# A change to a kernel

A Trainium2 kernel in raw Bass. Each change is traced through the code before it is run; then its result is given, and at the end why.

## The inputs

From the reference program:

~~~python
D_MODEL = 1024
BATCH = 1
SEQ = 256
DEPTH = 2
MEM_LEN = 256
HEAD_DIM = 64
ROPE_THETA = 500000.0
ROPE_DIM = HEAD_DIM // 4
NORM_EPS = 1e-5
POOL_WINDOWS = (2, 4, 8, 16)
POOL_GROUPS = 4
POOL_GROUP_DIM = D_MODEL // 16
POOL_DIM = POOL_GROUPS * POOL_GROUP_DIM
MOBA_HEADS = (D_MODEL - POOL_DIM) // HEAD_DIM
MOBA_DIM = MOBA_HEADS * HEAD_DIM
MOBA_BLOCK = 256
MOBA_TOPK = 3
MOBA_QC = 16
AB_IN = POOL_DIM + 3 * MOBA_DIM
NSA_HEADS = D_MODEL // HEAD_DIM
NSA_GROUPS = 4
NSA_HPG = NSA_HEADS // NSA_GROUPS
NSA_KV_DIM = NSA_GROUPS * HEAD_DIM
CMP_LEN = 32
CMP_STRIDE = 16
CMP_HIDDEN = 4 * HEAD_DIM
SLC_BLOCK = 64
SLC_TOPN = 16
WINDOW = 512
NSA_QC = 32
FORCE_SCORE = 1e4
C_IN = NSA_HEADS * HEAD_DIM + 6 * NSA_KV_DIM + 3 * NSA_HEADS
XA_HEADS = 4
XA_DIM = XA_HEADS * HEAD_DIM
D_FF = 2816
N_EXPERTS = 8
TOP_K = 2
D_FF_EXPERT = 3584
N_EVEN = (DEPTH + 1) // 2
N_ODD = DEPTH // 2
kernel_name = 'hybrid_pool_moba_nsa_moe_decoder'
~~~

The reference program's inputs, by name, type and shape:

~~~text
x: float32 [1, 256, 1024]
mem: float32 [1, 256, 1024]
positions: int32 [256]
norm_g: float32 [2, 3, 1024]
mem_g: float32 [1024]
final_g: float32 [1024]
w_in_ab: float32 [1, 1024, 2560]
pool_w: float32 [1, 4, 64, 64]
pool_scale: float32 [1, 256]
w_out_ab: float32 [1, 1024, 1024]
ffn_w_gate: float32 [1, 1024, 2816]
ffn_w_up: float32 [1, 1024, 2816]
ffn_w_down: float32 [1, 2816, 1024]
w_in_c: float32 [1, 1024, 2608]
cmp_pe_k: float32 [1, 32, 64]
cmp_pe_v: float32 [1, 32, 64]
cmp_k_w1: float32 [1, 2048, 256]
cmp_k_w2: float32 [1, 256, 64]
cmp_v_w1: float32 [1, 2048, 256]
cmp_v_w2: float32 [1, 256, 64]
w_out_c: float32 [1, 1024, 1024]
router_w: float32 [1, 1024, 8]
moe_w_gate: float32 [1, 8, 1024, 3584]
moe_w_up: float32 [1, 8, 1024, 3584]
moe_w_down: float32 [1, 8, 3584, 1024]
xa_wq: float32 [2, 1024, 256]
xa_wkv: float32 [2, 1024, 512]
xa_wo: float32 [2, 256, 1024]
~~~

## The kernel

This version passes the check below. Parts that the changes do not touch are left out, as marked.

~~~python
import math
from contextlib import ExitStack, contextmanager
import numpy as np
import concourse.bass as bass
from concourse import mybir
F32 = mybir.dt.float32
F32R = mybir.dt.float32r
BF16 = mybir.dt.bfloat16
I32 = mybir.dt.int32
U32 = mybir.dt.uint32
ALU = mybir.AluOpType
ACT = mybir.ActivationFunctionType
AX = mybir.AxisListType.X
P = 128
D = 1024
S = 256
TT = S // P
KD = D // P
DH = 64
# ... lines 20 to 29 left out
NCMP = (S - CMP_LEN) // CMP_STRIDE + 1
# ... lines 31 to 36 left out
NE = 8
# ... lines 38 to 42 left out
PARTS = 4
# ... lines 44 to 61 left out
class Tally:
    def __init__(self):
        self.n, self.i, self.per = {}, None, {}
    def value(self, sem):
        n = self.n.get(sem.name, 0)
        per = self.per.get(sem.name, 0)
        return n if self.i is None or not per else self.i * per + n
    def next(self, sem, k=1):
        self.n[sem.name] = self.n.get(sem.name, 0) + k
        return self.value(sem)
    @contextmanager
    def loop(self, eng, start, count, per):
        before = dict(self.n)
# ... lines 75 to 90 left out
def build(nc, x, mem, positions, norm_g, mem_g, final_g, w_in_ab, pool_w, pool_scale, w_out_ab,
# ... lines 92 to 95 left out
    with ctx:
        def sb(name, shape, dt=F32):
            return ctx.enter_context(nc.sbuf_tensor(name, shape, dt))
        def sem(name):
            return ctx.enter_context(nc.semaphore(name))
        ring = sb("ring", [P, RING, SLOT])
        xs = sb("xs", [P, TT, D])
# ... lines 103 to 105 left out
        hT_lo = sb("hT_lo", [P, KD, S], F32R)
        ident = sb("ident", [P, P])
        identb = sb("identb", [P, P], BF16)
        causal = sb("causal", [P, P], BF16)
        cmask = sb("cmask", [P, TT, 4, NCMP])
# ... lines 111 to 120 stand in the diff
        pscale = small[:, 7 * KD:7 * KD + 2]
        pe_kv = small[:, 7 * KD + 2:NROWS].rearrange("p (v j) -> p v j", v=2)
        pw = sb("pw", [P, 2, DH])
        w2 = sb("w2", [P, 2, 2, DH])
        rw = sb("rw", [P, KD, NE])
# ... lines 126 to 138 left out
        rstd = sb("rstd", [P, TT])
# ... lines 140 to 143 left out
        coef = sb("coef", [P, 8])
        sg = sb("sg", [P, TT, 48])
# ... lines 146 to 156 stand in the diff
        most = sb("most", [P, 2])
        rounds = sb("rounds", [P, 1], I32)
# ... lines 159 to 161 left out
        turned_x = ExitStack()
        hT = turned_x.enter_context(nc.sbuf_tensor("hT", [P, KD, S], F32))
# ... lines 164 to 170 stand in the diff
        sc = first_kv[:, 0:480].rearrange("p (t h n) -> p t h n", t=TT, h=16)
        ec = first_kv[:, 480:960].rearrange("p (t h n) -> p t h n", t=TT, h=16)
# ... lines 173 to 187 left out
        moe_g, fin_g = flat_band[:, 0:D], flat_band[:, D:2 * D]
# ... lines 189 to 197 left out
        X = flat_band[:, :].rearrange("p (v f g n j) -> p v f g n j", v=2, f=2, g=GROUPS, n=16)
# ... lines 199 to 215 left out
        x_hi = sb("x_hi", [P, KD, P], F32R)
        x_lo = sb("x_lo", [P, KD, P], F32R)
        a_hi = sb("a_hi", [P, 4, P], F32R)
# ... lines 219 to 224 stand in the diff
        rows_in = h[:, 0, :]
        token_rows = nc.dram_tensor("token_rows", (S, D), F32).ap()
        ps = ctx.enter_context(nc.psum_tensor("ps", [P, 8, 512], F32))
# ... lines 228 to 232 left out
        first_weights = [sem(f"first_weights_{q}") for q in range(PARTS)]
        weights_used = sem("weights_used")
        act_turn_full, act_turn_done = sem("act_turn_full"), sem("act_turn_done")
        dve_turn_full, dve_turn_done = sem("dve_turn_full"), sem("dve_turn_done")
        scores_ready, nmax_ready, probs_ready = sem("scores_ready"), sem("nmax_ready"), sem("probs_ready")
# ... lines 238 to 243 left out
        dve_step, act_step = sem("dve_step"), sem("act_step")
        squared, rms_ready, rstd_ready = sem("squared"), sem("rms_ready"), sem("rstd_ready")
# ... lines 246 to 251 left out
        rT_ready = [sem("rT_ready_act"), sem("rT_ready_dve")]
        h_ready = sem("h_ready")
        angles_ready, tables_ready = sem("angles_ready"), sem("tables_ready")
        gains_loaded = sem("gains_loaded")
# ... lines 256 to 264 left out
        x_hi_ready, x_lo_ready = sem("x_hi_ready"), sem("x_lo_ready")
# ... lines 266 to 268 left out
        f_part_used = sem("f_part_used")
        ffn_added = sem("ffn_added")
# ... lines 271 to 276 stand in the diff
        rows_asked = sem("rows_asked")
        scattered, added = sem("scattered"), sem("added")
# ... lines 279 to 282 left out
        def rows(w, r0, k):
            return w[bass.ds(r0, k * P), :].rearrange("(k p) n -> p k n", p=P)
# ... lines 285 to 297 left out
        FFN_FIRST = len(HEAD_UNITS)
        FFN_LOOP = FFN_FIRST + 1
        FFN_LAST = FFN_LOOP + 4
        MID_FIRST = FFN_LAST + 1
        MOE_FIRST = MID_FIRST + len(MID_UNITS)
        LAST = ESTEPS - 1
        FIRST_ORDER = [("g", 0), ("u", 0)]
        for s in range(1, ESTEPS):
            FIRST_ORDER += [("g", s), ("u", s), ("d", s - 1)]
        LOOP_ORDER = FIRST_ORDER[:2] + [("d", LAST)] + FIRST_ORDER[2:]
# ... lines 308 to 311 left out
        FIRST_PARTS = PARTS * len(FIRST_ORDER)
# ... lines 313 to 361 left out
        def _(sp):
# ... lines 363 to 392 left out
            sp.dma_start(xs[:, :, :], x[0].rearrange("(t p) d -> p t d", p=P)).then_inc(x_loaded, 16)
# ... lines 394 to 411 left out
            def ring_free(unit):
                if unit < RING:
                    sp.wait_ge(weights_used, t.value(weights_used) + unit - RING + 2)
                else:
                    sp.wait_ge(lo_ready, t.value(lo_ready) - PARTS * (RING - 1))
# ... lines 417 to 430 left out
            sp.wait_ge(routed, 1)
            n_more = sp.value_load(rounds[0:1, 0:1], min_val=NE - 1, max_val=2 * NE - 1)
# ... lines 433 to 444 left out
        def _(pool):
            steps = [0]
            def step(ins):
                ins.then_inc(pool_step, 1)
                steps[0] += 1
                pool.wait_ge(pool_step, steps[0])
# ... lines 451 to 453 left out
            step(pool.affine_select(out=ident[:, :], in_=zeros[:, 0:P], compare_op=ALU.not_equal, fill=1.0,
                                    base=0, pattern=[[-1, P]], channel_multiplier=1))
# ... lines 456 to 461 left out
            step(pool.affine_select(out=identb[:, :], in_=zeros[:, 0:P], compare_op=ALU.not_equal, fill=1.0,
                                    base=0, pattern=[[-1, P]], channel_multiplier=1))
            step(pool.affine_select(out=causal[:, :], in_=zeros[:, 0:P], compare_op=ALU.is_ge, fill=-BIG,
                                    base=0, pattern=[[-1, P]], channel_multiplier=1))
            for hd in range(4):
                step(pool.affine_select(out=cmask[:, :, hd, :], in_=zeros[:, 0:TT * NCMP].rearrange("p (t n) -> p t n", t=TT),
                                        compare_op=ALU.is_ge, fill=-BIG, base=-(CMP_LEN - 1),
                                        pattern=[[P, TT], [-CMP_STRIDE, NCMP]], channel_multiplier=1))
            step(pool.memset(of_head[:, :], 1.0))
            step(pool.affine_select(out=of_head[:, :], in_=of_head[:, :], compare_op=ALU.is_ge, fill=0.0,
                                    base=0, pattern=[[-NCMP, 8]], channel_multiplier=1))
            step(pool.affine_select(out=of_head[:, :], in_=of_head[:, :], compare_op=ALU.is_ge, fill=0.0,
                                    base=NCMP - 1, pattern=[[NCMP, 8]], channel_multiplier=-1))
# ... lines 475 to 481 stand in the diff
                for tt in range(TT):
                    step(pool.tensor_scalar(band[:, g, tt, 0:16], counts[:, :], 1.0 / w, None, ALU.max))
                step(pool.affine_select(out=band[:, g, :, :], in_=band[:, g, :, :], compare_op=ALU.is_ge, fill=0.0,
                                        base=0, pattern=[[-P, TT], [1, S]], channel_multiplier=-1))
                step(pool.affine_select(out=band[:, g, :, :], in_=band[:, g, :, :], compare_op=ALU.is_ge, fill=0.0,
                                        base=w - 1, pattern=[[P, TT], [-1, S]], channel_multiplier=1))
            for g in range(4):
                for tt in range(TT):
                    step(pool.tensor_tensor(band[:, g, tt, tt * P:(tt + 1) * P], band[:, g, tt, tt * P:(tt + 1) * P],
                                            ident[:, :], ALU.subtract))
            pool.nop().then_inc(consts_ready, 1)
            pool.wait_ge(pv_done, 2 * (MOBA_UNITS + 1 + 2 + 8))
            pool.dma_start(moe_g, norm_g[1, 2].partition_broadcast(P)).then_inc(gains_loaded, 16)
            pool.dma_start(fin_g, final_g.partition_broadcast(P)).then_inc(gains_loaded, 16)
            t = Tally()
            def fetch():
# ... lines 498 to 509 stand in the diff
        def _(pe):
            t = Tally()
            def clear():
                for full, done in ((act_turn_full, act_turn_done), (dve_turn_full, dve_turn_done), (pv_full, pv_done)):
                    if t.value(full):
                        pe.wait_ge(done, t.value(full))
# ... lines 516 to 531 left out
            def turn_half(of, half, stands=None, follows=True):
                if stands is not None:
                    stands()
                if follows:
                    turned_stand()
                clear()
                for j in range(2):
                    for n in range(2):
                        for tt in range(TT):
                            k = 4 * half + 2 * j + n
                            mm = pe.transpose(ps[:, 4 + j, (n * TT + tt) * P:(n * TT + tt + 1) * P],
                                              of[:, tt, k * P:(k + 1) * P], ident[:, :])
                    mm.then_inc(xT_full, 1)
                    t.next(xT_full)
# ... lines 546 to 548 left out
            def x_stands():
# ... lines 550 to 577 left out
            def project(n, fresh=None, needs=None, after={}, between=None):
                each = PART // n if n >= P else KD
                b = [acc(tt) for tt in range(TT)]
                for q, ks in enumerate([range(k, min(k + each, KD)) for k in range(0, KD, each)]):
                    if fresh is not None:
                        pe.wait_ge(hT_lo_ready, fresh + ks[-1] // 2 + 1)
# ... lines 584 to 591 left out
            def turned_q(fresh):
                b = [acc(pr) for pr in range(2)]
                for q in range(2):
# ... lines 595 to 597 left out
                    for k in range(4 * q, 4 * q + 4):
                        if k % 2 == 0:
                            pe.wait_ge(hT_lo_ready, fresh + k // 2 + 1)
# ... lines 601 to 667 left out
            def scores(q_of, k_of, is_causal):
# ... lines 669 to 762 left out
            def pool_weights():
                pe.wait_ge(pooled_ready, 1)
                for pr in range(2):
                    for j in range(2):
                        half = slice(j * DH, (j + 1) * DH)
# ... lines 768 to 806 left out
            fresh = t.value(xT_full)
            project(512, after={1: lambda: turn_half(xs, 0, x_before)})
            cross(0, fresh)
            fresh = t.value(xT_full) - 2
# ... lines 811 to 858 left out
            fresh = t.value(xT_full)
# ... lines 860 to 895 left out
            def compressed():
# ... lines 897 to 906 left out
                mm.then_inc(dve_turn_full, 1)
                t.next(dve_turn_full)
            def cmp_scores():
# ... lines 910 to 917 left out
                mm.then_inc(dve_turn_full, 1)
# ... lines 919 to 949 left out
            pe.wait_ge(dve_turn_done, t.value(dve_turn_full))
# ... lines 951 to 974 left out
            pe.wait_ge(dve_turn_done, k1)
# ... lines 976 to 996 left out
            pe.wait_ge(probs_ready, 2 * scores.k)
# ... lines 998 to 1000 left out
            fresh = t.value(xT_full)
# ... lines 1002 to 1039 stand in the diff
                    mm = pe.matmul(ps[:, 7, S:S + 1], sel[:, tt, :], token[:, tt:tt + 1], start=(tt == 0), stop=(tt == TT - 1))
                mm.then_inc(row_of_full, 1)
            def turn_rows():
                pe.wait_ge(rows_landed, t.next(rows_landed, 16))
                for k in range(KD):
                    mm = pe.transpose(ps[:, 2 + k // 4, (k % 4) * P:(k % 4 + 1) * P], rows_in[:, k * P:(k + 1) * P], ident[:, :])
                mm.then_inc(gathered, 1)
# ... lines 1047 to 1060 left out
            def part(terms, bnks, first_, last):
# ... lines 1062 to 1064 left out
                for (hi, lo, at), bnk in zip(terms, bnks):
                    w_h = w_hi[:, st, at:at + 512]
                    pe.matmul(ps[:, bnk, :], hi, w_h, start=first_ and (bnk != part.open), stop=False, skip_group_check=True)
                    part.open = bnk
                    pe.matmul(ps[:, bnk, :], lo, w_h, start=False, stop=False, skip_group_check=True)
                pe.wait_ge(lo_ready, t.value(lo_ready))
                for (hi, lo, at), bnk in zip(terms, bnks):
                    mm = pe.matmul(ps[:, bnk, :], hi, w_lo[:, st, at:at + 512], start=False, stop=last, skip_group_check=True)
# ... lines 1073 to 1080 stand in the diff
            def e_down(first_, last):
                for q in range(PARTS):
                    part.open = None
                    part([(a_hi[:, q, :], a_lo[:, q, :], c * 512) for c in range(2)], (0, 1), first_ and q == 0,
                         last and q == PARTS - 1)
            def e_turn():
                pe.wait_ge(e_act_ready, t.next(e_act_ready))
                for kc in range(4):
# ... lines 1089 to 1101 stand in the diff
                    if s or not first_:
                        pe.wait_ge(a_hi_ready, t.value(e_turned))
                        pe.wait_ge(a_lo_ready, t.value(e_turned))
                        if s == 1 and not first_:
                            pe.wait_ge(out_hi_ready, t.next(out_hi_ready))
                            pe.wait_ge(out_lo_ready, t.next(out_lo_ready))
                        e_down(s == 1, s == 0)
                    e_turn()
                    if s in (2, 3) and not first_:
                        if s == 2:
                            pe.wait_ge(selT_ready, t.value(selT_full))
                        else:
# ... lines 1114 to 1126 stand in the diff
                expert(False)
            pe.wait_ge(a_hi_ready, t.value(e_turned))
# ... lines 1129 to 1136 left out
        def _(sc_):
            t = Tally()
            def step(ins):
                ins.then_inc(act_step, 1)
                sc_.wait_ge(act_step, t.next(act_step))
            def turned_block(dst, n=512, rows_=P, scale=1.0):
                sc_.wait_ge(act_turn_full, t.next(act_turn_full))
                sc_.activation(dst, ps[0:rows_, 4, 0:n], ACT.Copy, scale=scale).then_inc(act_turn_done, 1)
# ... lines 1145 to 1147 left out
            def high(slot, q, width=PART):
# ... lines 1149 to 1151 left out
                sc_.activation(f_w_hi[:, high.k % F_STAGES, 0:width], ring[:, slot % RING, q * PART:q * PART + width],
                               ACT.Copy).then_inc(f_hi_ready, 1)
# ... lines 1154 to 1161 left out
            def turn_half(gain, half):
                for j in range(2):
                    pair_in(gain, 4 * half + 2 * j, 4 + j)
            def squares(c, of=xs, into=ss):
                if c:
                    sc_.wait_ge(squared, t.value(squared))
                for tt in range(TT):
                    half = of[:, tt, c * 512:(c + 1) * 512]
# ... lines 1170 to 1186 left out
            def exps(a, buf, is_causal, between=None, scale=None):
                for tt in range(TT):
# ... lines 1189 to 1193 left out
                    for c in range(4):
                        ins = sc_.activation(pr[:, c, :], ps[:, 2 * tt + c // 2, c % 2 * keys:(c % 2 + 1) * keys], ACT.Exp,
                                             bias=nmax[:, a % 2, 4 * tt + c:4 * tt + c + 1],
                                             scale=1.0 if scale is None else scale[:, tt:tt + 1])
                    ins.then_inc(probs_ready, 1)
# ... lines 1199 to 1202 left out
            def y_high(ks):
                sc_.wait_ge(xT_full, t.next(xT_full))
                sc_.activation(hT_hi[:, ks, :], ps[:, 5, :].rearrange("p (k s) -> p k s", k=2), ACT.Copy).then_inc(hT_hi_ready, 1)
            def k_stands(layer):
                sc_.wait_ge(act_turn_full, t.next(act_turn_full))
                sc_.activation(x_kT[layer], ps[:, 4, :].rearrange("p (j s) -> p j s", j=2), ACT.Copy, scale=SCALE).then_inc(act_turn_done, 1)
            def cross(layer, slot, then=None):
# ... lines 1210 to 1222 left out
                sc_.activation(x_qT[:, 0, :], ps[:, (c - 1) % 2, 0:S], ACT.Copy).then_inc(acc_free[0], 1)
                sc_.activation(first_table[:, :], half_pi[:, :], ACT.Exp)
                high(slot + 1, 1)
                sc_.wait_ge(rstd_ready, t.next(rstd_ready))
# ... lines 1227 to 1348 left out
            def silus(s):
                for tt in range(TT):
                    sc_.activation(sgate[:, tt * FSTEP:(tt + 1) * FSTEP], ps[:, bank_of(s) + tt, 0:FSTEP], ACT.Silu,
                                   scale=rstd[:, tt:tt + 1]).then_inc(silu_ready, 1)
# ... lines 1353 to 1365 left out
            sc_.wait_ge(rstd_ready, t.next(rstd_ready))
# ... lines 1367 to 1459 left out
            for half in range(2):
                sc_.wait_ge(xT_full, t.value(xT_full) + 1)
                t.next(xT_full, 2)
                for n in range(2):
                    k = 4 * half + n
                    ins = sc_.activation(hT[:, k, :], ps[:, 4, n * S:(n + 1) * S], ACT.Copy, scale=gT[:, 5, k:k + 1])
                ins.then_inc(rT_ready[0], 1)
                squares(half)
# ... lines 1468 to 1475 stand in the diff
                        sc_.wait_ge(weights_ready[slot], t.next(weights_ready[slot], 16))
                    n = t.value(hi_ready)
                    if not isinstance(n, int) or n >= STAGES:
                        sc_.wait_ge(part_used, n - STAGES + 1)
                    sc_.activation(w_hi[:, high_e.k % STAGES, :], raw(slot, q), ACT.Copy).then_inc(hi_ready, 1)
# ... lines 1481 to 1483 left out
            def save_x():
                sc_.wait_ge(gathered, t.next(gathered))
                sc_.activation(x_hi[:, :, :].rearrange("p (b a) c -> p b (a c)", b=2), ps[:, 2:4, :], ACT.Copy).then_inc(x_hi_ready, 1)
            def save_down():
                sc_.activation(out_hi[:, :].rearrange("p (c n) -> p c n", c=2), ps[:, 0:2, :], ACT.Copy).then_inc(out_hi_ready, 1)
            def e_save_turned():
                sc_.wait_ge(e_turned, t.next(e_turned))
                sc_.activation(a_hi[:, :, :].rearrange("p a b -> p (a b)"), ps[:, 6, :], ACT.Copy).then_inc(a_hi_ready, 1)
            def expert(slots, first_):
                for s in range(ESTEPS):
# ... lines 1494 to 1496 left out
                    if s == 1 and not first_:
                        sc_.wait_ge(part_used, t.value(hi_ready) - PARTS)
                        save_down()
                    if s == 5:
                        sc_.wait_ge(selT_full, t.next(selT_full))
                        sc_.activation(selT[:, :], ps[:, 7, 0:S], ACT.Copy).then_inc(selT_ready, 1)
                    high_e(slots["u", s])
                    sc_.wait_ge(part_used, t.value(hi_ready) - PARTS)
                    sc_.activation(e_gate[:, :], ps[:, 4, :], ACT.Silu).then_inc(e_silu_ready, 1)
                    if s or not first_:
# ... lines 1507 to 1514 stand in the diff
            high_e(END_SLOT)
            sc_.wait_ge(part_used, t.value(hi_ready))
            save_down()
            for tt in range(TT):
                sc_.wait_ge(last_added, tt + 1)
                sc_.activation(h[:, tt, :], xs[:, tt, :], ACT.Square, scale=D ** -0.5, accum_out=ss[:, 0, tt:tt + 1]).then_inc(squared, 1)
# ... lines 1521 to 1523 left out
        def _(ve):
            t = Tally()
            def step(ins):
                ins.then_inc(dve_step, 1)
                ve.wait_ge(dve_step, t.next(dve_step))
            def turned_block(dst, n=512, scale=None):
                ve.wait_ge(dve_turn_full, t.next(dve_turn_full))
# ... lines 1531 to 1534 left out
                ins.then_inc(dve_turn_done, 1)
            def low(slot, q, width=PART):
# ... lines 1537 to 1540 left out
                ve.tensor_tensor(f_w_lo[:, st, 0:width], ring[:, slot % RING, q * PART:q * PART + width],
                                 f_w_hi[:, st, 0:width].bitcast(F32), ALU.subtract).then_inc(f_lo_ready, 1)
# ... lines 1543 to 1551 left out
            def turn_half(gain, half):
                for j in range(2):
                    pair_in(gain, 4 * half + 2 * j, 4 + j)
            def root(into=rstd):
                ve.wait_ge(rms_ready, t.next(rms_ready))
                ve.reciprocal(into[:, :], rms[:, :]).then_inc(rstd_ready, 1)
                ve.wait_ge(rstd_ready, t.next(rstd_ready))
# ... lines 1559 to 1568 left out
            def add_x(tt, c, full, n):
                part = xs[:, tt, c * 512:(c + 1) * 512]
                ve.tensor_tensor(part, ps[:, acc(tt, full, n), :], part, ALU.add).then_inc(acc_free[tt], 1)
# ... lines 1572 to 1607 left out
            def y_low(ks):
                t.next(xT_full)
                ve.wait_ge(hT_hi_ready, t.next(hT_hi_ready))
                ve.tensor_tensor(hT_lo[:, ks, :], ps[:, 5, :].rearrange("p (k s) -> p k s", k=2),
                                 hT_hi[:, ks, :].bitcast(F32), ALU.subtract).then_inc(hT_lo_ready, 1)
# ... lines 1613 to 1870 left out
            def compressed():
                ve.wait_ge(dve_turn_full, t.next(dve_turn_full))
                for par in range(2):
                    half = slice(par * DH, (par + 1) * DH)
# ... lines 1875 to 1880 left out
                ve.nop().then_inc(dve_turn_done, 1)
                ve.nop().then_inc(cmp_kv_ready, 1)
            def cmp_shift():
                ve.wait_ge(dve_turn_full, t.next(dve_turn_full))
# ... lines 1885 to 1888 left out
                ins.then_inc(dve_turn_done, 1)
                ve.wait_ge(dve_turn_done, t.value(dve_turn_full))
# ... lines 1891 to 1893 left out
                ve.tensor_tensor(flat, flat, cmx[:, 0, :].unsqueeze(2).to_broadcast([P, 32, NCMP]), ALU.subtract).then_inc(cmp_shifted, 1)
            sgv = sg[:, :, :].rearrange("p t (h b) -> p t h b", b=3)
            def cmp_weigh():
# ... lines 1897 to 1903 left out
                ve.tensor_tensor(flat, flat, cmx[:, 3, :].unsqueeze(2).to_broadcast([P, 32, NCMP]), ALU.mult).then_inc(cmp_probs, 1)
# ... lines 1905 to 1971 left out
            for half in range(2):
                ve.wait_ge(xT_full, t.next(xT_full, 2))
                for n in range(2):
                    k = 4 * half + 2 + n
                    ins = ve.tensor_scalar(hT[:, k, :], ps[:, 5, n * S:(n + 1) * S], gT[:, 5, k:k + 1], None, ALU.mult)
                ins.then_inc(rT_ready[1], 1)
                if half == 0:
                    add_x(1, 1, f_part_used, parts)
# ... lines 1980 to 2028 stand in the diff
                    ve.wait_ge(hi_ready, t.next(hi_ready))
                    st = low_e.k % STAGES
                    ve.tensor_tensor(w_lo[:, st, :], raw(slot, q), w_hi[:, st, :].bitcast(F32), ALU.subtract).then_inc(lo_ready, 1)
                    low_e.k += 1
            low_e.k = 0
            def save_x():
                ve.wait_ge(x_hi_ready, t.next(x_hi_ready))
                ve.tensor_tensor(x_lo[:, :, :].rearrange("p (b a) c -> p b (a c)", b=2), ps[:, 2:4, :],
                                 x_hi[:, :, :].rearrange("p (b a) c -> p b (a c)", b=2).bitcast(F32), ALU.subtract).then_inc(x_lo_ready, 1)
            def save_down():
                ve.wait_ge(out_hi_ready, t.next(out_hi_ready))
                ve.tensor_tensor(out_lo[:, :].rearrange("p (c n) -> p c n", c=2), ps[:, 0:2, :],
                                 out_hi[:, :].rearrange("p (c n) -> p c n", c=2).bitcast(F32), ALU.subtract).then_inc(out_lo_ready, 1)
            def e_save_turned():
                ve.wait_ge(a_hi_ready, t.next(a_hi_ready))
                ve.tensor_tensor(a_lo[:, :, :].rearrange("p a b -> p (a b)"), ps[:, 6, :],
                                 a_hi[:, :, :].rearrange("p a b -> p (a b)").bitcast(F32), ALU.subtract).then_inc(a_lo_ready, 1)
            def add_scattered(tt, b, of, done):
                ve.wait_ge(scattered, t.next(scattered))
                part = xs[:, tt, :].rearrange("p (c n) -> p c n", c=2)
# ... lines 2049 to 2054 stand in the diff
                    if s == 1 and not first_:
                        save_down()
                    if s in (3, 4) and not first_:
                        add_scattered(s - 3, 2, bass.ds(it, 1), added)
                    if s == LAST - 1:
                        ve.wait_ge(selT_full, t.next(selT_full))
                        choose(it + 1)
# ... lines 2062 to 2065 left out
                    if s or not first_:
                        low_e(slots["d", s - 1 if s else LAST])
                    ve.wait_ge(part_used, t.value(hi_ready) - (PARTS if s or not first_ else 0))
# ... lines 2069 to 2077 stand in the diff
            e_save_turned()
            low_e(END_SLOT)
# ... lines 2080 to 2085 stand in the diff
                ve.scalar_tensor_tensor(h[:, tt, :], xs[:, tt, :], rstd[:, tt:tt + 1], fin_g[:, :], ALU.mult, ALU.mult).then_inc(out_ready, 1)
_INS = ["x", "mem", "positions", "norm_g", "mem_g", "final_g", "w_in_ab", "pool_w", "pool_scale", "w_out_ab",
# ... lines 2088 to 2104 left out
~~~

## The check

Each version is built for the chip and then run in the instruction-level simulator with its race detector on. The run must end, and the outputs must be finite and agree with the reference within bounds. A version can fail by a data race, a semaphore race, a deadlock, NaN or inf, wrong values, a read of memory that it has not written, or a refusal by the build. The simulator fills memory that was never written with NaN and refuses most reads of bytes that still belong to an earlier tile. The race detector takes semaphore waits and drains, with what follows from them, as order. Queue order serves between TensorE's matmuls and transposes, except in the row-tile case below; on another engine it does not order a compute instruction's write after an earlier compute instruction's read, whatever the distance. It also counts as data races, when nothing orders them, two engines on one PSUM bank and 32-partition quadrant, reads included; two matmuls from different row tiles of one tiling mode into one bank and quadrant; and two Pool instructions in which different Q7 cores both read or both write the same 16 partitions, the cores being counted from each operand's start partition. A wait on an engine's compute instruction covers its earlier compute instructions. Most reads of SBUF or PSUM bytes last written under another tensor's name are refused, padding included.

## Change 1, to the kernel above

~~~diff
--- before.py
+++ after.py
@@ -111,10 +111,11 @@
         of_head = sb("of_head", [P, 8])
         zeros = sb("zeros", [P, 2 * P])
         band = sb("band", [P, 4, TT, S])
-        before = sb("before", [P, P])
-        ones = sb("ones", [P, P])
-        iota128 = sb("iota128", [P, P])
-        iota8 = iota128[:, 0:NE]
+        before = sb("before", [P, P], BF16)
+        ones = sb("ones", [P, P], BF16)
+        iota129 = sb("iota129", [P, P + 1])
+        iota8, iota128 = iota129[:, 0:NE], iota129[:, 1:P + 1]
+        hot = sb("hot", [P, 2, TT, NE])
         NROWS = 7 * KD + 2 + 2 * 16
         small = sb("small", [P, NROWS])
         gT = small[:, 0:7 * KD].rearrange("p (g k) -> p g k", g=7)
@@ -146,11 +147,9 @@
         kcmpT = sb("kcmpT", [P, 2, 2, NCMP])
         hidT = sb("hidT", [P, 2, 2, GROUPS * NCMP])
         cmx = sb("cmx", [P, 4, 32])
-        logit = sb("logit", [P, TT, NE])
         top = sb("top", [P, TT, 8])
         topi = sb("topi", [P, TT, 8], U32)
-        topf = sb("topf", [P, TT, 8])
-        member = sb("member", [P, TT, NE])
+        member = sb("member", [P, TT, NE], BF16)
         gap = sb("gap", [P, 4, TT])
         gate = sb("gate", [P, TT, 3 * NE + 1])
         rank = hidT[:, :, :, :].rearrange("p v k n -> p (v k n)")[:, 0:TT * 3 * NE].rearrange("p (t e) -> p t e", t=TT)
@@ -164,7 +163,6 @@
         turned_x.close()
         hT_hi = early("hT_hi", [P, KD, S], F32R)
         kvm = early("kvm", [P, 2, TT, KV_COLS])
-        hot = kvm[:, 0, 0, 0:2 * TT * NE].rearrange("p (j t e) -> p j t e", j=2, t=TT)
         mem_x = kvm[:, :, :, :].rearrange("p l t c -> p (l t c)")[:, 0:TT * D].rearrange("p (t d) -> p t d", t=TT)
         kvm_v = kvm[:, :, :, 256:KV_COLS].rearrange("p l t (h d) -> p l t h d", d=DV)
         first_kv = kvm[:, 0, :, :].rearrange("p t c -> p (t c)")
@@ -219,6 +217,7 @@
         a_lo = sb("a_lo", [P, 4, P], F32R)
         e_act = sb("e_act", [P, ESTEP])
         e_gate = sb("e_gate", [P, ESTEP])
+        first_sel = e_act[:, 0:TT * P].rearrange("p (t s) -> p t s", t=TT)
         out_hi, out_lo = sb("out_hi", [P, D], F32R), sb("out_lo", [P, D], F32R)
         sel = sb("sel", [P, TT, P])
         selT = sb("selT", [P, S], F32R)
@@ -271,6 +270,9 @@
         out_hi_ready, out_lo_ready = sem("out_hi_ready"), sem("out_lo_ready")
         gap_ready, gap_exp, members_ready, routed = sem("gap_ready"), sem("gap_exp"), sem("members_ready"), sem("routed")
         sel_ready, gathered = sem("sel_ready"), sem("gathered")
+        first_sel_ready, first_full = sem("first_sel_ready"), sem("first_full")
+        first_hi_ready, first_lo_ready = sem("first_hi_ready"), sem("first_lo_ready")
+        totals_full, totals_taken = sem("totals_full"), sem("totals_taken")
         selT_full, selT_ready = sem("selT_full"), sem("selT_ready")
         rows_stored, row_of_full, row_of_ready, rows_landed = (sem("rows_stored"), sem("row_of_full"), sem("row_of_ready"),
                                                                sem("rows_landed"))
@@ -475,7 +477,7 @@
             step(pool.memset(v_heads[:, :, :, DH:DV], 1.0))
             step(pool.affine_select(out=before[:, :], in_=zeros[:, 0:P], compare_op=ALU.is_ge, fill=1.0,
                                     base=0, pattern=[[-1, P]], channel_multiplier=1))
-            step(pool.iota(iota128[:, :], [[1, P]], base=0, channel_multiplier=0, allow_small_or_imprecise_dtypes=True))
+            step(pool.iota(iota129[:, :], [[1, P + 1]], base=0, channel_multiplier=0, allow_small_or_imprecise_dtypes=True))
             step(pool.iota(token[:, :], [[P, TT]], base=0, channel_multiplier=1, allow_small_or_imprecise_dtypes=True))
             pool.wait_ge(counts_ready, 1)
             for g, w in enumerate(WINDOWS):
@@ -498,12 +500,16 @@
                 pool.wait_ge(row_of_ready, t.next(row_of_ready))
                 pool.sem_inc(rows_asked, 1)
                 pool.indirect_dma_start(rows_in, None, token_rows[:, :], bass.IndirectOffsetOnAxis(ap=row_of[:, 0:1], axis=0)).then_inc(rows_landed, 16)
-            pool.wait_ge(h_ready, 1)
+            pool.wait_ge(gains_loaded, 16 * 2)
+            pool.wait_ge(rstd_ready, 7)
+            for tt in range(TT):
+                step(pool.tensor_scalar(h[:, tt, :], xs[:, tt, :], rstd[:, tt:tt + 1], None, ALU.mult))
+                step(pool.tensor_tensor(h[:, tt, :], h[:, tt, :], moe_g[:, :], ALU.mult))
             pool.dma_start(token_rows.rearrange("(t p) d -> p t d", p=P), h[:, :, :]).then_inc(rows_stored, 16)
             pool.wait_ge(rows_stored, 16)
+            fetch()
             pool.wait_ge(routed, 1)
             n_more = pool.value_load(rounds[0:1, 0:1], min_val=NE - 1, max_val=2 * NE - 1)
-            fetch()
             with t.loop(pool, 0, n_more, {row_of_ready: 1}) as it:
                 fetch()
         @block.tensor
@@ -1002,38 +1008,39 @@
             project(512, after={1: lambda: turn_half(xs, 0, x_before)})
             cross(1, fresh)
             b = 6
-            for half in range(2):
-                if half:
-                    turn_half(xs, 1, x_stands, False)
-                for j in range(2):
-                    pe.wait_ge(rT_ready[j], half + 1)
-                for tt in range(TT):
-                    for k in range(4 * half, 4 * half + 4):
+            def logits(k0):
+                for tt in range(TT):
+                    for k in (k0, k0 + 1):
                         mm = pe.matmul(ps[:, b, tt * NE:(tt + 1) * NE], hT[:, k, tt * P:(tt + 1) * P], rw[:, k, :],
                                        start=(tt == k == 0), stop=(k == KD - 1), skip_group_check=True)
                         if tt == k == 0:
                             mm.then_inc(weights_used, 1)
-            mm.then_inc(dve_turn_full, 1)
+                return mm
+            pe.wait_ge(rT_ready[0], 1)
+            logits(0)
+            pe.wait_ge(rT_ready[1], 1)
+            turn_half(xs, 1, x_stands, False)
+            logits(2)
+            pe.wait_ge(rT_ready[0], 2)
+            logits(4)
+            pe.wait_ge(rT_ready[1], 2)
+            logits(6).then_inc(dve_turn_full, 1)
             t.next(dve_turn_full)
             pe.wait_ge(members_ready, t.next(members_ready))
-            pe.wait_ge(dve_turn_done, t.value(dve_turn_full))
+            b = 7
             pe.matmul(ps[:, b, 0:NE], before[:, :], member[:, 0, :], start=True, stop=True)
             pe.matmul(ps[:, b, NE:2 * NE], ones[:, :], member[:, 0, :], start=True, stop=False)
-            pe.matmul(ps[:, b, NE:2 * NE], before[:, :], member[:, 1, :], start=False, stop=True)
+            pe.matmul(ps[:, b, NE:2 * NE], before[:, :], member[:, 1, :], start=False, stop=True).then_inc(dve_turn_full, 1)
+            t.next(dve_turn_full)
             pe.matmul(ps[:, b, 2 * NE:3 * NE], ones[:, :], member[:, 0, :], start=True, stop=False)
-            pe.matmul(ps[:, b, 2 * NE:3 * NE], ones[:, :], member[:, 1, :], start=False, stop=True).then_inc(dve_turn_full, 1)
-            t.next(dve_turn_full)
-            clear()
-            pe.wait_ge(probs_ready, 2 * scores.k)
-            pe.wait_ge(h_ready, 1)
-            def gather():
-                pe.wait_ge(sel_ready, t.next(sel_ready))
-                for k in range(KD):
-                    for tt in range(TT):
-                        mm = pe.matmul(ps[:, 2 + k // 4, (k % 4) * P:(k % 4 + 1) * P], h[:, tt, k * P:(k + 1) * P],
-                                       sel[:, tt, :], start=(tt == 0), stop=(tt == TT - 1))
-                mm.then_inc(gathered, 1)
-                t.next(gathered)
+            pe.matmul(ps[:, b, 2 * NE:3 * NE], ones[:, :], member[:, 1, :], start=False, stop=True).then_inc(totals_full, 1)
+            pe.wait_ge(first_sel_ready, 1)
+            for k in range(KD):
+                for tt in range(TT):
+                    mm = pe.matmul(ps[:, 2 + k // 4, (k % 4) * P:(k % 4 + 1) * P], xs[:, tt, k * P:(k + 1) * P],
+                                   first_sel[:, tt, :], start=(tt == 0), stop=(tt == TT - 1))
+                if k % 2:
+                    mm.then_inc(first_full, 1)
             def find_rows():
                 pe.wait_ge(sel_ready, t.next(sel_ready))
                 for tt in range(TT):
@@ -1073,8 +1080,10 @@
                 mm.then_inc(part_used, 1)
                 t.next(part_used)
             part.k = 0
-            def e_wide(bnk):
+            def e_wide(bnk, fresh=False):
                 for q in range(PARTS):
+                    if fresh:
+                        pe.wait_ge(first_lo_ready, q + 1)
                     part.open = None
                     part([(x_hi[:, 2 * q + n, :], x_lo[:, 2 * q + n, :], n * 512) for n in range(2)], (bnk, bnk),
                          q == 0, q == PARTS - 1)
@@ -1089,13 +1098,12 @@
                     mm = pe.transpose(ps[:, 6, kc * P:(kc + 1) * P], e_act[:, kc * P:(kc + 1) * P], ident[:, :])
                 mm.then_inc(e_turned, 1)
                 t.next(e_turned)
-            pe.wait_ge(routed, 1)
-            n_more = pe.value_load(rounds[0:1, 0:1], min_val=NE - 1, max_val=2 * NE - 1)
             def expert(first_):
-                pe.wait_ge(x_hi_ready, t.value(gathered))
-                pe.wait_ge(x_lo_ready, t.value(gathered))
+                if not first_:
+                    pe.wait_ge(x_hi_ready, t.value(gathered))
+                    pe.wait_ge(x_lo_ready, t.value(gathered))
                 for s in range(ESTEPS):
-                    e_wide(4)
+                    e_wide(4, first_ and s == 0)
                     e_wide(5)
                     if s == LAST:
                         turn_rows()
@@ -1114,13 +1122,17 @@
                             pe.wait_ge(added, t.next(added))
                         scatter(s - 2, 2)
                     if s == 4:
+                        if first_:
+                            pe.wait_ge(sel_ready, t.next(sel_ready))
+                            pe.wait_ge(totals_taken, 1)
                         turn_sel()
                     if s == LAST - 1:
                         find_rows()
                     if s == LAST - 1 and not first_:
                         pe.wait_ge(added, t.next(added))
-            gather()
             expert(True)
+            pe.wait_ge(routed, 1)
+            n_more = pe.value_load(rounds[0:1, 0:1], min_val=NE - 1, max_val=2 * NE - 1)
             with t.loop(pe, 0, n_more, {lo_ready: NPARTS, part_used: NPARTS, e_act_ready: ESTEPS, e_turned: ESTEPS,
                                       sel_ready: 1, rows_landed: 16, gathered: 1, scattered: 2, added: 2, selT_full: 1,
                                       out_hi_ready: 1, out_lo_ready: 1}) as it:
@@ -1468,8 +1480,6 @@
             root()
             sc_.wait_ge(gap_ready, t.next(gap_ready))
             sc_.activation(gap[:, 1, :], gap[:, 0, :], ACT.Exp).then_inc(gap_exp, 1)
-            sc_.wait_ge(routed, 1)
-            n_more = sc_.value_load(rounds[0:1, 0:1], min_val=NE - 1, max_val=2 * NE - 1)
             def high_e(slot):
                 for q in range(PARTS):
                     if q == 0:
@@ -1507,8 +1517,14 @@
                         high_e(slots["d", s - 1 if s else LAST])
                 save_x()
             t.n.update({w.name: trunk_loads[w.name] for w in weights_ready})
-            save_x()
+            for q in range(PARTS):
+                sc_.wait_ge(first_full, q + 1)
+                for k in (2 * q, 2 * q + 1):
+                    ins = sc_.activation(x_hi[:, k, :], ps[:, 2 + k // 4, (k % 4) * P:(k % 4 + 1) * P], ACT.Copy, scale=gT[:, 5, k:k + 1])
+                ins.then_inc(first_hi_ready, 1)
             expert(FIRST_SLOTS, True)
+            sc_.wait_ge(routed, 1)
+            n_more = sc_.value_load(rounds[0:1, 0:1], min_val=NE - 1, max_val=2 * NE - 1)
             with t.loop(sc_, 0, n_more, {**SLOT_LOADS, hi_ready: NPARTS, e_turned: ESTEPS, selT_full: 1, gathered: 1}) as it:
                 expert(LOOP_SLOTS, False)
             e_save_turned()
@@ -1980,49 +1996,45 @@
             root()
             ve.wait_ge(dve_turn_full, t.next(dve_turn_full))
             for tt in range(TT):
-                ins = ve.tensor_scalar(logit[:, tt, :], ps[:, 6, tt * NE:(tt + 1) * NE], rstd[:, tt:tt + 1], None, ALU.mult)
-            ins.then_inc(dve_turn_done, 1)
-            ve.wait_ge(dve_turn_done, t.value(dve_turn_full))
+                ins = ve.max(top[:, tt, :], ps[:, 6, tt * NE:(tt + 1) * NE])
+            step(ins)
             for tt in range(TT):
-                step(ve.max(top[:, tt, :], logit[:, tt, :]))
-                step(ve.max_index(topi[:, tt, :], top[:, tt, :], logit[:, tt, :]))
-            ve.tensor_tensor(gap[:, 0, :], top[:, :, 1], top[:, :, 0], ALU.subtract).then_inc(gap_ready, 1)
-            step(ve.tensor_copy(topf[:, :, :], topi[:, :, :]))
-            for j in range(2):
-                for tt in range(TT):
-                    ins = ve.tensor_scalar(hot[:, j, tt, :], iota8, topf[:, tt, j:j + 1], None, ALU.is_equal)
+                ins = ve.max_index(topi[:, tt, :], top[:, tt, :], ps[:, 6, tt * NE:(tt + 1) * NE])
             step(ins)
+            step(ve.tensor_tensor(hot[:, :, :, :], iota8.unsqueeze(1).unsqueeze(1).to_broadcast([P, 2, TT, NE]),
+                                  topi[:, :, 0:2].rearrange("p t j -> p j t").unsqueeze(3).to_broadcast([P, 2, TT, NE]), ALU.is_equal))
             ve.tensor_tensor(member[:, :, :], hot[:, 0], hot[:, 1], ALU.add).then_inc(members_ready, 1)
-            ve.wait_ge(gains_loaded, 16 * 2)
+            step(ve.tensor_tensor(gap[:, 0, :], top[:, :, 1], top[:, :, 0], ALU.subtract))
+            ve.tensor_tensor(gap[:, 0, :], gap[:, 0, :], rstd[:, :], ALU.mult).then_inc(gap_ready, 1)
+            ve.wait_ge(dve_turn_full, t.next(dve_turn_full))
+            step(ve.scalar_tensor_tensor(rank[:, :, 0:NE], ps[:, 7, 0:TT * NE].rearrange("p (t e) -> p t e", t=TT), 1.0,
+                                         member[:, :, :], ALU.add, ALU.mult))
             for tt in range(TT):
-                ins = ve.scalar_tensor_tensor(h[:, tt, :], xs[:, tt, :], rstd[:, tt:tt + 1], moe_g[:, :], ALU.mult, ALU.mult)
-            ins.then_inc(h_ready, 1)
-            ve.wait_ge(gap_exp, 1)
-            step(ve.tensor_scalar(gap[:, 2, :], gap[:, 1, :], 1.0, None, ALU.add))
-            step(ve.reciprocal(gap[:, 2, :], gap[:, 2, :]))
-            step(ve.tensor_tensor(gap[:, 3, :], gap[:, 1, :], gap[:, 2, :], ALU.mult))
-            for tt in range(TT):
-                step(ve.tensor_scalar(gate[:, tt, 1:NE + 1], hot[:, 0, tt, :], gap[:, 2, tt:tt + 1], None, ALU.mult))
-                step(ve.scalar_tensor_tensor(gate[:, tt, 1:NE + 1], hot[:, 1, tt, :], gap[:, 3, tt:tt + 1], gate[:, tt, 1:NE + 1],
-                                             ALU.mult, ALU.add))
-            ve.wait_ge(dve_turn_full, t.next(dve_turn_full))
-            for tt in range(TT):
-                step(ve.scalar_tensor_tensor(rank[:, tt, 0:NE], ps[:, 6, tt * NE:(tt + 1) * NE], 1.0, member[:, tt, :],
-                                             ALU.add, ALU.mult))
-            step(ve.tensor_scalar(rank[:, :, 0:NE], rank[:, :, 0:NE], -1.0, None, ALU.add))
-            ve.tensor_reduce(most[:, 0:1], ps[:, 6, 2 * NE:3 * NE], AX, ALU.max).then_inc(dve_turn_done, 1)
-            ve.wait_ge(dve_turn_done, t.value(dve_turn_full))
-            for j in range(1, 3):
-                step(ve.tensor_scalar(rank[:, :, j * NE:(j + 1) * NE], rank[:, :, 0:NE], -float(P * j), None, ALU.add))
-                step(ve.tensor_copy(gate[:, :, j * NE + 1:(j + 1) * NE + 1], gate[:, :, 1:NE + 1]))
-            step(ve.tensor_scalar(most[:, 1:2], most[:, 0:1], P + 0.5, float(NE), ALU.is_gt, ALU.mult))
-            step(ve.tensor_scalar(most[:, 1:2], most[:, 1:2], float(NE - 1), None, ALU.add))
-            ve.tensor_copy(rounds[:, :], most[:, 1:2]).then_inc(routed, 1)
-            ve.wait_ge(routed, 1)
-            n_more = ve.value_load(rounds[0:1, 0:1], min_val=NE - 1, max_val=2 * NE - 1)
+                ins = ve.tensor_scalar(first_sel[:, tt, :], iota128, rank[:, tt, 0:1], rstd[:, tt:tt + 1], ALU.is_equal, ALU.mult)
+            ins.then_inc(first_sel_ready, 1)
+            ve.wait_ge(totals_full, 1)
+            ve.tensor_reduce(most[:, 0:1], ps[:, 7, 2 * NE:3 * NE], AX, ALU.max).then_inc(totals_taken, 1)
+            ve.wait_ge(totals_taken, 1)
+            def rest_of_routing():
+                for j in range(1, 3):
+                    step(ve.tensor_scalar(rank[:, :, j * NE:(j + 1) * NE], rank[:, :, 0:NE], -float(P * j), None, ALU.add))
+                ve.wait_ge(gap_exp, 1)
+                step(ve.tensor_scalar(gap[:, 2, :], gap[:, 1, :], 1.0, None, ALU.add))
+                step(ve.reciprocal(gap[:, 2, :], gap[:, 2, :]))
+                step(ve.tensor_tensor(gap[:, 3, :], gap[:, 1, :], gap[:, 2, :], ALU.mult))
+                for tt in range(TT):
+                    step(ve.tensor_scalar(gate[:, tt, 1:NE + 1], hot[:, 0, tt, :], gap[:, 2, tt:tt + 1], None, ALU.mult))
+                    step(ve.scalar_tensor_tensor(gate[:, tt, 1:NE + 1], hot[:, 1, tt, :], gap[:, 3, tt:tt + 1], gate[:, tt, 1:NE + 1],
+                                                 ALU.mult, ALU.add))
+                for j in range(1, 3):
+                    step(ve.tensor_copy(gate[:, :, j * NE + 1:(j + 1) * NE + 1], gate[:, :, 1:NE + 1]))
+                step(ve.tensor_scalar(most[:, 1:2], most[:, 0:1], P + 0.5, float(NE), ALU.is_gt, ALU.mult))
+                step(ve.tensor_scalar(most[:, 1:2], most[:, 1:2], float(NE - 1), None, ALU.add))
+                ve.tensor_copy(rounds[:, :], most[:, 1:2]).then_inc(routed, 1)
+                ve.wait_ge(routed, 1)
             def choose(it):
                 for tt in range(TT):
-                    ins = ve.tensor_scalar(sel[:, tt, :], iota128[:, :], rank[:, tt, bass.ds(it, 1)], None, ALU.is_equal)
+                    ins = ve.tensor_scalar(sel[:, tt, :], iota128, rank[:, tt, bass.ds(it, 1)], None, ALU.is_equal)
                 ins.then_inc(sel_ready, 1)
             def low_e(slot):
                 for q in range(PARTS):
@@ -2049,6 +2061,9 @@
                 ve.scalar_tensor_tensor(part, ps[:, b:b + 2, :], gate[:, tt, of], part, ALU.mult, ALU.add).then_inc(done, 1)
             def expert(slots, first_, it):
                 for s in range(ESTEPS):
+                    if first_ and s == 2:
+                        choose(0)
+                        rest_of_routing()
                     low_e(slots["g", s])
                     if s or not first_:
                         e_save_turned()
@@ -2069,9 +2084,14 @@
                     ve.wait_ge(e_silu_ready, t.next(e_silu_ready))
                     ve.tensor_tensor(e_act[:, :], ps[:, 5, :], e_gate[:, :], ALU.mult).then_inc(e_act_ready, 1)
                 save_x()
-            choose(0)
-            save_x()
+            for q in range(PARTS):
+                ve.wait_ge(first_hi_ready, q + 1)
+                for k in (2 * q, 2 * q + 1):
+                    ins = ve.scalar_tensor_tensor(x_lo[:, k, :], ps[:, 2 + k // 4, (k % 4) * P:(k % 4 + 1) * P], gT[:, 5, k:k + 1],
+                                                  x_hi[:, k, :].bitcast(F32), ALU.mult, ALU.subtract)
+                ins.then_inc(first_lo_ready, 1)
             expert(FIRST_SLOTS, True, 0)
+            n_more = ve.value_load(rounds[0:1, 0:1], min_val=NE - 1, max_val=2 * NE - 1)
             with t.loop(ve, 0, n_more, {hi_ready: NPARTS, e_silu_ready: ESTEPS, a_hi_ready: ESTEPS, x_hi_ready: 1,
                                       scattered: 2, selT_full: 1, row_of_full: 1, out_hi_ready: 1}) as it:
                 expert(LOOP_SLOTS, False, it + 1)
@@ -2080,6 +2100,7 @@
             save_down()
             for tt in range(TT):
                 add_scattered(tt, 2 + 2 * tt, slice(NE, NE + 1), last_added)
+            ve.wait_ge(gains_loaded, 16 * 2)
             for tt in range(TT):
                 ve.wait_ge(rms_ready, t.next(rms_ready))
                 step(ve.reciprocal(rstd[:, tt:tt + 1], rms[:, tt:tt + 1]))
~~~

### Trace

1. Hunks in order:
 - Tensors: `before`, `ones` and `member` become BF16. `iota129` [P,129] gives views `iota8` (0..7) and `iota128` (1..128). `hot` gets its own storage. `logit` and `topf` go.
 - `first_sel` is a view of `e_act`. Six semaphores are new: `first_sel_ready`, `first_full`, `first_hi_ready`, `first_lo_ready`, `totals_full`, `totals_taken`.
 - Pool: iota fills 129 columns. Pool now computes `h` from `xs`, `rstd` and `moe_g`. `fetch()` moves ahead of the `routed` wait.
 - PE routing: `logits(k0)` in pairs into bank 6. Counts and totals go into bank 7. The first gather goes into banks 2 and 3, raising `first_full` every two k.
 - PE expert: `e_wide` waits `first_lo_ready`. The `sel_ready` and `totals_taken` waits move to s == 4. `n_more` is loaded after `expert(True)`.
 - ACT: the first `save_x` becomes four quarter copies with scale `gT[:,5,k]`. `n_more` is later.
 - DVE: routing is rewritten, `rest_of_routing` runs at s == 2, `x_lo` is formed by quarters, and a `gains_loaded` wait is added at the end.

2. Space and names. `before` and `ones` shrink by 256 bytes per partition each, `member` by 32, and `logit` and `topf` drop 64 each; `hot` adds 128 and the iota 4. The total falls, so no space fault arises. `e_act` and `first_sel` are one tensor under one name, 256 columns; `e_turn` transposes four blocks of 128, so `e_act` holds 512.

3. Logits. Does the reordering break the accumulation? The first matmul is tt = 0, k = 0 with start, and it clears bank 6. Every other matmul finds its column's bit clear and overwrites, or set and adds. The stop is at k = 7. ACT writes k = 0, 1 then 4, 5 (`rT_ready[0]`), and DVE writes 2, 3 then 6, 7 (`rT_ready[1]`). Pairs 0, 2, 4, 6 follow waits 1, 1, 2, 2. `turn_half(xs, 1, ...)` overwrites banks 4 and 5 only after both `rT_ready` reached 1. Closed.

4. DVE top-k. `ve.max` reads raw bank 6 logits. `rstd` is positive, so the order is unchanged, and the gap is multiplied by `rstd` afterwards. `hot` compares indices 0..7 with `topi` converted to fp32, exact at that size. Only one input of `max_index` is in PSUM. Closed.

5. Ranks. With -1.0 removed, a member's rank is 1-based and a nonmember's is 0. `iota128` now holds 1..128, so rank r matches slot r - 1 and 0 matches nothing. For j = 1 the subtraction of 128 leaves nonmembers at -128, still unmatched. Counts up to 256 accumulate in fp32 from bf16 ones. Values agree.

6. Bank 7. Question: is PE finished with bank 7 when DVE reads it? PE issues
 `pe.matmul(ps[:, b, NE:2 * NE], before[:, :], member[:, 1, :], start=False, stop=True).then_inc(dve_turn_full, 1)`
 and then, with no wait, the two matmuls into `ps[:, b, 2 * NE:3 * NE]` with b = 7, the second raising `totals_full`. DVE does
 `ve.wait_ge(dve_turn_full, t.next(dve_turn_full))`
 followed by `ve.scalar_tensor_tensor(rank[:, :, 0:NE], ps[:, 7, 0:TT * NE]...`.
 That read covers columns 0..15 on all 128 partitions, and the two totals matmuls write columns 16..23 of the same bank on all four quadrants. DVE's wait covers only the first three matmuls. DVE waits for `totals_full` later, after `first_sel`. PE waits for nothing from DVE until `first_sel_ready`, after the totals. So the read and the writes are unordered in both directions. The Trainium skill's page "PSUM — Partial Sum Buffer" says that a TensorE write and a VectorE read in one bank and quadrant collide even at disjoint columns. The check counts exactly this. This is a fault.

7. Was it so before? The old version put the increment of `dve_turn_full` on the last totals matmul, so DVE's read followed all five. The change moved it two matmuls earlier, which opens the overlap.

8. Banks 2 and 3, first gather. PE runs k = 0..7 with k // 4 choosing bank 2 or 3 and no wait inside. After k = 1, `first_full` becomes 1. ACT, q = 0, waits for 1 and reads bank 2 columns 0..255. PE meanwhile writes k = 2, 3 into bank 2 columns 256..511. Nothing orders these, so the bank is shared between a TensorE write and a ScalarE read. At q = 1 PE is on bank 3, so ACT's reads of bank 2 are then free of PE. At q = 2, `first_full` 3 comes after k = 5, and PE writes k = 6, 7 in bank 3 while ACT reads k = 4, 5: the same fault again.

9. Same banks, ACT against DVE. DVE at q = 0 waits `first_hi_ready` 1 and reads bank 2 for k = 0, 1, while ACT needs only `first_full` 2 to read bank 2 for k = 2, 3. Two readers in one bank and quadrant are unordered; reads count too. The old `save_x` pair was ordered whole: ACT, then DVE behind `x_hi_ready`.

10. Pool's `h`. Pool waits `gains_loaded` 32 and `rstd_ready` 7, then multiplies through `step`, with each instruction waited for. The seven gain vectors suggest seven roots, but the other `root()` calls lie in omitted lines, so the count is not settled there. `xs` is next written by `add_scattered` after `scattered`, which follows PE's matmuls behind `rows_landed`, and that follows Pool's store. Ordered.

11. Order of waits. `choose(0)` at s == 2 raises `sel_ready` to 1, which PE awaits at s == 4. `find_rows` takes the second at s == LAST - 1, raised by `choose(it + 1)`. `routed` comes from DVE at s == 2 and needs only `gap_exp`, which ACT raises before `expert`. `totals_taken` needs `totals_full`, which PE raises before waiting `first_sel_ready`. No cycle shows.

12. First `x_hi` and `x_lo`. `first_sel` carries `rstd`, and ACT and DVE apply `gT[:,5,k]`, the same gain as for `hT`. `x_lo` is product minus `x_hi`. PE waits `first_lo_ready` q + 1, and DVE forms it after `first_hi_ready`, so both operands stand. Values close.

13. Weighing. Values, addresses and waits trace through in the printed lines, apart from the unseen `rstd_ready` count. The bank conflicts depend on no schedule, because no semaphore separates the accesses. The first met is DVE's rank read of bank 7 against PE's totals matmuls; the quarter-by-quarter hand-over of banks 2 and 3 follows, with PE against ACT and ACT against DVE. The forecast is a failure reported as a data race on a PSUM bank.

Verdict before the run: it fails with a data race (chance of passing: 4 in 100).

### Result

The version failed with a data race.

~~~text
PsumBankConflict: PSUM bank conflict (core 0): DVE READ(ps) and the earlier PE WRITE(ps) both use PSUM bank 7, partitions 0-31, and nothing orders them: the earlier instruction is PE instruction #2658 and engine DVE is only synchronized with PE instructions through #2656.
Prior Instruction I-3386 :  PE Matmult out=[dt.float32@ps_set+3600:[[4096, 128], [1, 8]]] in=[dt.bfloat16@member_set+8:[[16, 128], [1, 8]], dt.bfloat16@ones_set:[[128, 128], [1, 128]]] start_tensor_calc=False stop_tensor_calc=True tile_size=(128, 128) tile_position=(0, 0)  update:S[totals_full]++1
Current Instruction I-7556 : DVE TensorScalarPtr wait:S[dve_turn_full]>=27 out=[dt.float32@hidT_set:[[240, 128], [24, 2], [1, 8]]] in=[dt.float32@ps_set+3584:[[4096, 128], [1, 16]], 1, dt.bfloat16@member_set:[[16, 128], [1, 16]]] op0=AluOpType.add reverse0=False op1=AluOpType.mult reverse1=False apply_transpose=False is_tensor_scalar_addr=False is_scalar_tensor_tensor=True is_tensor_tensor_scan=False negate_second_output=False  update:S[dve_step]++1
~~~

## Trying a fix

Step 6 found it: PE #2658 is the second totals matmul, columns 16..23, and `dve_turn_full` 27 orders DVE only through #2656. Totals move to bank 6, whose readers precede `members_ready`. Steps 8 and 9 are the same slip: each quarter q gets bank q.

~~~diff
--- before.py
+++ after.py
@@ -1033,10 +1033,10 @@
             pe.matmul(ps[:, b, NE:2 * NE], before[:, :], member[:, 1, :], start=False, stop=True).then_inc(dve_turn_full, 1)
             t.next(dve_turn_full)
-            pe.matmul(ps[:, b, 2 * NE:3 * NE], ones[:, :], member[:, 0, :], start=True, stop=False)
-            pe.matmul(ps[:, b, 2 * NE:3 * NE], ones[:, :], member[:, 1, :], start=False, stop=True).then_inc(totals_full, 1)
+            pe.matmul(ps[:, 6, 2 * NE:3 * NE], ones[:, :], member[:, 0, :], start=True, stop=False)
+            pe.matmul(ps[:, 6, 2 * NE:3 * NE], ones[:, :], member[:, 1, :], start=False, stop=True).then_inc(totals_full, 1)
             pe.wait_ge(first_sel_ready, 1)
             for k in range(KD):
                 for tt in range(TT):
-                    mm = pe.matmul(ps[:, 2 + k // 4, (k % 4) * P:(k % 4 + 1) * P], xs[:, tt, k * P:(k + 1) * P],
+                    mm = pe.matmul(ps[:, k // 2, (k % 2) * P:(k % 2 + 1) * P], xs[:, tt, k * P:(k + 1) * P],
                                    first_sel[:, tt, :], start=(tt == 0), stop=(tt == TT - 1))
                 if k % 2:
@@ -1521,5 +1521,5 @@
                 sc_.wait_ge(first_full, q + 1)
                 for k in (2 * q, 2 * q + 1):
-                    ins = sc_.activation(x_hi[:, k, :], ps[:, 2 + k // 4, (k % 4) * P:(k % 4 + 1) * P], ACT.Copy, scale=gT[:, 5, k:k + 1])
+                    ins = sc_.activation(x_hi[:, k, :], ps[:, k // 2, (k % 2) * P:(k % 2 + 1) * P], ACT.Copy, scale=gT[:, 5, k:k + 1])
                 ins.then_inc(first_hi_ready, 1)
             expert(FIRST_SLOTS, True)
@@ -2014,5 +2014,5 @@
             ins.then_inc(first_sel_ready, 1)
             ve.wait_ge(totals_full, 1)
-            ve.tensor_reduce(most[:, 0:1], ps[:, 7, 2 * NE:3 * NE], AX, ALU.max).then_inc(totals_taken, 1)
+            ve.tensor_reduce(most[:, 0:1], ps[:, 6, 2 * NE:3 * NE], AX, ALU.max).then_inc(totals_taken, 1)
             ve.wait_ge(totals_taken, 1)
             def rest_of_routing():
@@ -2088,5 +2088,5 @@
                 ve.wait_ge(first_hi_ready, q + 1)
                 for k in (2 * q, 2 * q + 1):
-                    ins = ve.scalar_tensor_tensor(x_lo[:, k, :], ps[:, 2 + k // 4, (k % 4) * P:(k % 4 + 1) * P], gT[:, 5, k:k + 1],
+                    ins = ve.scalar_tensor_tensor(x_lo[:, k, :], ps[:, k // 2, (k % 2) * P:(k % 2 + 1) * P], gT[:, 5, k:k + 1],
                                                   x_hi[:, k, :].bitcast(F32), ALU.mult, ALU.subtract)
                 ins.then_inc(first_lo_ready, 1)
~~~

Bank 7 then holds only counts while DVE reads ranks. `e_act_ready` orders the totals read before `e_turn` reuses bank 6, and `first_lo_ready` 4 orders banks 0 and 1 before `e_down`. No semaphore count or space total changes. The remaining risks are earlier readers of banks 0 and 1, the Pool count of 7, and the left-out order of SP's weight loads against `routed`. A pass is the likelier outcome. Chance of passing: 77 in 100.

The patched version passed the check.

The pass confirms the patched version as a whole and settles, for the simulator, the forecast's three risks that rested on left-out lines. It was not run on a chip. The patch cures the fault: ranks and quarters still go out early, and no wait or count was added. The hand-over of banks 2 and 3 was never reported as a fault, so the need for that part was not tested alone.

## Why change 1 failed

The rule is bank and 32-partition quadrant, not bytes; it stands in the check and on the Trainium skill's page "PSUM — Partial Sum Buffer".

A run on a chip would be harmed if the accesses overlap: the page measures TensorE writes against VectorE reads raising the collision error at disjoint columns, with mostly wrong read data. This kernel on a chip: not run.

The trace in hindsight. Step 6 decided it, with the right pair and columns, and step 7 names the protection lost.

Step 11 is false in "needs only `gap_exp`": `rest_of_routing()` runs at `s == 2`, so DVE must first pass the waits of steps 0 and 1, such as `e_silu_ready`. No cycle follows from that, and the patched version keeps this order without deadlock. Step 1 says that the `totals_taken` wait moves; it is new, and only the `sel_ready` wait moves.

Steps 8 and 9 named a second fault in banks 2 and 3. By the printed lines it is real, but no run reported it, since the first conflict ended the run. The patched version gives each quarter a bank of its own, which removes it.

Step 10's count of seven `rstd_ready` rested on left-out lines; the pass settles it for the simulator.

To carry over. When a semaphore increment is moved to an earlier matmul so that another engine may start sooner, check every later PE write into the same PSUM bank and quadrant, disjoint columns included, that nothing orders after that engine's access. Do the same when a gather that was handed over whole is handed over in parts, and check two reading engines against each other as well.
